# Reordering of the Vector engine's weight sums and activation-sum splits at the start of each FFN input stage

A Trainium2 kernel in raw Bass, reviewed for correctness before it was run.

## The reference

~~~python
import jax, jax.numpy as jnp
from jax import lax
import numpy as np
D_MODEL = 2048
BATCH = 1
SEQ = 256
DEPTH = 1
HEAD_DIM = 128
MIX_WIDTH = D_MODEL
A_WIDTH = MIX_WIDTH // 2
B_WIDTH = MIX_WIDTH - A_WIDTH
A_HEADS = A_WIDTH // HEAD_DIM
B_SUB_DIM = HEAD_DIM // 2
B_HEADS = B_WIDTH // (2 * B_SUB_DIM)
B_VDIM = 2 * B_SUB_DIM
IN_WIDTH = 3 * A_WIDTH + 3 * B_WIDTH
D_FF = 5632
ROPE_THETA = 500000.0
ROPE_FRACTION = 4
DILATED_PATTERNS = ((128, 1), (512, 4), (2048, 16))
Q_BLOCK = 128
EPS = 1e-6
kernel_name = "hybrid_dilated_diff_macaron_block"
def rms_norm(x, g):
    x32 = x.astype(jnp.float32)
    y = x32 * lax.rsqrt(jnp.mean(x32 * x32, axis=-1, keepdims=True) + EPS)
    return (y * g.astype(jnp.float32)).astype(x.dtype)
def swiglu_ffn(x, g, w_in, w_out):
    h = rms_norm(x, g)
    gate, up = jnp.split(h @ w_in, 2, axis=-1)
    return (jax.nn.silu(gate) * up) @ w_out
def partial_rope(x):
    S, hd = x.shape[1], x.shape[-1]
    rd = hd // ROPE_FRACTION
    half = rd // 2
    inv = ROPE_THETA ** (-jnp.arange(0, rd, 2, dtype=jnp.float32) / rd)
    ang = jnp.arange(S, dtype=jnp.float32)[:, None] * inv[None, :]
    bshape = (S,) + (1,) * (x.ndim - 3) + (half,)
    cos = jnp.cos(ang).reshape(bshape).astype(x.dtype)
    sin = jnp.sin(ang).reshape(bshape).astype(x.dtype)
    x1, x2, xp = x[..., :half], x[..., half:rd], x[..., rd:]
    return jnp.concatenate([x1 * cos - x2 * sin, x2 * cos + x1 * sin, xp], axis=-1)
def dilated_offsets():
    offs = []
    for window, dil in DILATED_PATTERNS:
        half = window // (2 * dil)
        offs.append(dil * jnp.arange(-half, half + 1, dtype=jnp.int32))
    return offs
def dilated_mixture_attention(q, k, v):
    B, H, S, hd = q.shape
    scale = hd ** -0.5
    offsets = dilated_offsets()
    def block(i):
        start = i * Q_BLOCK
        qb = lax.dynamic_slice_in_dim(q, start, Q_BLOCK, axis=2)
        pos = start + jnp.arange(Q_BLOCK, dtype=jnp.int32)
        outs, lses = [], []
        for offs in offsets:
            kpos = pos[:, None] + offs[None, :]
            valid = (kpos >= 0) & (kpos < S)
            idx = jnp.clip(kpos, 0, S - 1)
            kg = k[:, :, idx]
            vg = v[:, :, idx]
            s = jnp.einsum('bhqd,bhqkd->bhqk', qb, kg).astype(jnp.float32) * scale
            s = jnp.where(valid[None, None], s, -jnp.inf)
            lse = jax.nn.logsumexp(s, axis=-1)
            p = jnp.exp(s - lse[..., None])
            outs.append(jnp.einsum('bhqk,bhqkd->bhqd', p.astype(v.dtype), vg))
            lses.append(lse)
        o = jnp.stack(outs, axis=3)
        w = jax.nn.softmax(jnp.stack(lses, axis=-1), axis=-1)
        return jnp.einsum('bhqg,bhqgd->bhqd', w.astype(v.dtype), o)
    out = lax.map(block, jnp.arange(S // Q_BLOCK))
    return out.transpose(1, 2, 0, 3, 4).reshape(B, H, S, hd)
def differential_attention(q, k, v, lam):
    B, H, S = q.shape[:3]
    scale = q.shape[-1] ** -0.5
    def block(i):
        qb = lax.dynamic_slice_in_dim(q, i * Q_BLOCK, Q_BLOCK, axis=2)
        s = jnp.einsum('bhqcd,bhkcd->bhcqk', qb, k).astype(jnp.float32) * scale
        p = jax.nn.softmax(s, axis=-1)
        a = p[:, :, 0] - lam * p[:, :, 1]
        return jnp.einsum('bhqk,bhkd->bhqd', a.astype(v.dtype), v)
    out = lax.map(block, jnp.arange(S // Q_BLOCK))
    return out.transpose(1, 2, 0, 3, 4).reshape(B, H, S, v.shape[-1])
def hybrid_layer(x, layer_idx, ffn1_norm, ffn1_w_in, ffn1_w_out, mix_norm, w_in,
                 a_q_norm, a_k_norm, b_q_norm, b_k_norm,
                 lambda_q1, lambda_k1, lambda_q2, lambda_k2,
                 a_out_norm, b_out_norm, w_out, ffn2_norm, ffn2_w_in, ffn2_w_out):
    B, S, _ = x.shape
    x = x + 0.5 * swiglu_ffn(x, ffn1_norm, ffn1_w_in, ffn1_w_out)
    h = rms_norm(x, mix_norm)
    proj = h @ w_in
    a_q, a_k, a_v, b_q, b_k, b_v = jnp.split(
        proj, np.cumsum([A_WIDTH] * 3 + [B_WIDTH] * 2).tolist(), axis=-1)
    a_q = partial_rope(rms_norm(a_q.reshape(B, S, A_HEADS, HEAD_DIM), a_q_norm))
    a_k = partial_rope(rms_norm(a_k.reshape(B, S, A_HEADS, HEAD_DIM), a_k_norm))
    a_v = a_v.reshape(B, S, A_HEADS, HEAD_DIM)
    a_o = dilated_mixture_attention(a_q.transpose(0, 2, 1, 3), a_k.transpose(0, 2, 1, 3),
                                    a_v.transpose(0, 2, 1, 3))
    a_o = rms_norm(a_o, a_out_norm)
    b_q = partial_rope(rms_norm(b_q.reshape(B, S, B_HEADS, 2, B_SUB_DIM), b_q_norm))
    b_k = partial_rope(rms_norm(b_k.reshape(B, S, B_HEADS, 2, B_SUB_DIM), b_k_norm))
    b_v = b_v.reshape(B, S, B_HEADS, B_VDIM)
    lambda_init = 0.8 - 0.6 * float(np.exp(-0.3 * layer_idx))
    lam = (jnp.exp(jnp.sum(lambda_q1.astype(jnp.float32) * lambda_k1.astype(jnp.float32)))
           - jnp.exp(jnp.sum(lambda_q2.astype(jnp.float32) * lambda_k2.astype(jnp.float32)))
           + lambda_init)
    b_o = differential_attention(b_q.transpose(0, 2, 1, 3, 4), b_k.transpose(0, 2, 1, 3, 4),
                                 b_v.transpose(0, 2, 1, 3), lam)
    b_o = rms_norm(b_o, b_out_norm) * (1.0 - lambda_init)
    mixed = jnp.concatenate([a_o.transpose(0, 2, 1, 3).reshape(B, S, A_WIDTH),
                             b_o.transpose(0, 2, 1, 3).reshape(B, S, B_WIDTH)], axis=-1)
    x = x + mixed @ w_out
    x = x + 0.5 * swiglu_ffn(x, ffn2_norm, ffn2_w_in, ffn2_w_out)
    return x
def setup_inputs(seed: int = 0) -> dict:
    key = jax.random.key(seed)
    ks = jax.random.split(key, 20)
    f32 = jnp.float32
    def nrm(k, shape, scale):
        return jax.random.normal(k, shape, f32) * scale
    def gain(k, shape):
        return 1.0 + 0.02 * jax.random.normal(k, shape, f32)
    return {
        "x": jax.random.normal(ks[0], (BATCH, SEQ, D_MODEL), f32),
        "ffn1_norm": gain(ks[1], (DEPTH, D_MODEL)),
        "ffn1_w_in": nrm(ks[2], (DEPTH, D_MODEL, 2 * D_FF), D_MODEL ** -0.5),
        "ffn1_w_out": nrm(ks[3], (DEPTH, D_FF, D_MODEL), D_FF ** -0.5),
        "mix_norm": gain(ks[4], (DEPTH, D_MODEL)),
        "w_in": nrm(ks[5], (DEPTH, D_MODEL, IN_WIDTH), D_MODEL ** -0.5),
        "a_q_norm": gain(ks[6], (DEPTH, HEAD_DIM)),
        "a_k_norm": gain(ks[7], (DEPTH, HEAD_DIM)),
        "b_q_norm": gain(ks[8], (DEPTH, B_SUB_DIM)),
        "b_k_norm": gain(ks[9], (DEPTH, B_SUB_DIM)),
        "lambda_q1": nrm(ks[10], (DEPTH, B_SUB_DIM), 0.1),
        "lambda_k1": nrm(ks[11], (DEPTH, B_SUB_DIM), 0.1),
        "lambda_q2": nrm(ks[12], (DEPTH, B_SUB_DIM), 0.1),
        "lambda_k2": nrm(ks[13], (DEPTH, B_SUB_DIM), 0.1),
        "a_out_norm": gain(ks[14], (DEPTH, HEAD_DIM)),
        "b_out_norm": gain(ks[15], (DEPTH, B_VDIM)),
        "w_out": nrm(ks[16], (DEPTH, MIX_WIDTH, D_MODEL), MIX_WIDTH ** -0.5),
        "ffn2_norm": gain(ks[17], (DEPTH, D_MODEL)),
        "ffn2_w_in": nrm(ks[18], (DEPTH, D_MODEL, 2 * D_FF), D_MODEL ** -0.5),
        "ffn2_w_out": nrm(ks[19], (DEPTH, D_FF, D_MODEL), D_FF ** -0.5),
    }
def reference(x, ffn1_norm, ffn1_w_in, ffn1_w_out, mix_norm, w_in,
              a_q_norm, a_k_norm, b_q_norm, b_k_norm,
              lambda_q1, lambda_k1, lambda_q2, lambda_k2,
              a_out_norm, b_out_norm, w_out, ffn2_norm, ffn2_w_in, ffn2_w_out):
    for l in range(DEPTH):
        x = hybrid_layer(x, l, ffn1_norm[l], ffn1_w_in[l], ffn1_w_out[l], mix_norm[l], w_in[l],
                         a_q_norm[l], a_k_norm[l], b_q_norm[l], b_k_norm[l],
                         lambda_q1[l], lambda_k1[l], lambda_q2[l], lambda_k2[l],
                         a_out_norm[l], b_out_norm[l], w_out[l],
                         ffn2_norm[l], ffn2_w_in[l], ffn2_w_out[l])
    return x
_drawn_inputs = setup_inputs
def setup_inputs(seed=0):
    import zlib
    import numpy as np
    out = dict(_drawn_inputs(seed))
    spreads = {}
    factors = {'ffn1_norm': 4.724,
     'a_q_norm': 5.378,
     'a_k_norm': 5.477,
     'b_q_norm': 6.316,
     'b_k_norm': 5.483,
     'lambda_q1': 200.0,
     'a_out_norm': 99.676,
     'b_out_norm': 123.568,
     'ffn2_norm': 26.12,
     'lambda_q2': 59.568,
     'lambda_k2': 26.12}
    for name, (base, spread) in spreads.items():
        noise = np.random.default_rng([zlib.crc32(name.encode()), seed]).standard_normal(out[name].shape)
        drawn = base * np.exp(spread * noise) if base else spread * noise
        out[name] = __import__('jax').numpy.asarray(drawn.astype(out[name].dtype))
    for name, factor in factors.items():
        out[name] = (out[name] * factor).astype(out[name].dtype)
    return out
~~~

## The kernel before

This version passed the check below.

Parts that the change does not touch are left out, as marked.

~~~python
from contextlib import ExitStack
import numpy as np
import concourse.bass as bass
from concourse import mybir
ALU = mybir.AluOpType
ACT = mybir.ActivationFunctionType
F32 = mybir.dt.float32
F32R = mybir.dt.float32r
I32 = mybir.dt.int32
AX_X = mybir.AxisListType.X
P = 128
SEQ = 256
TT = SEQ // P
D = 2048
FF = 5632
HD = 128
SUB = 64
NC = 512
KT = 4
KD = D // P
KF = FF // P
EPS = 1e-6
ROPE_THETA = 500000.0
PATTERNS = ((128, 1), (512, 4), (2048, 16))
SCALE_A = HD ** -0.5
SCALE_B = SUB ** -0.5
LAMBDA_INIT = 0.8 - 0.6 * float(np.exp(-0.3 * 0))
MASKED = -1e30
ROOT_MAGIC = 0x5F3759DF
RAW = 4
RING = 4
UK = 2
PARTS_D = [KT] * (KD // KT)
UNITS_D = 2 * len(PARTS_D)
FFN_ITERS = FF // NC
HEADS_C = NC // HD
GROUP_AT = (2, 3, 0, 1)
GROUPS = len(GROUP_AT)
KS = 6
K_PLAIN = KD - 2 * KS
IN_LOOPS = FFN_ITERS - 1
IN_FIRST = 14
FIRST_LOADS = ((0, 0, 0), (0, KT, 1), (0, 2 * KT, 2), (0, 3 * KT, 3), (1, KT, 0), (1, 2 * KT, RAW), (1, 3 * KT, RAW + 1),
               (1, 0, 3))
G0, U0, B11, B12, B21, B22, T1 = range(7)
PLAIN_SLOT = 3
PRODUCTS = {"P1": B11, "P5": T1, "P2": B21, "P6": T1, "P7": B12, "P3": B22, "P4": B21}
PLAIN = {"GA": (G0, 0, 2, 0), "GB": (G0, 2, 2, 2), "UB": (U0, 0, 2, 0), "UC": (U0, 2, 2, 2)}
IN_SUMS = 6
def loop_units(i):
    up = {"P1": ("UB",), "P5": ("UC",)}
    order = []
    for name in ("P1", "P5", "P2", "P6", "P7", "P3", "GA", "GB", "P4"):
        if name in PLAIN:
            order.append((i, name) + PLAIN[name][:3])
# ... lines 56 to 59 left out
IN_ORDER = [unit for i in range(IN_LOOPS) for unit in loop_units(i)]
IN_ORDER += [(IN_LOOPS - 1, plain) + PLAIN[plain][:3] for plain in ("UB", "UC")]
IN_UNITS = len(IN_ORDER)
FIRST = {}
LAST = {}
for v, (i, name, _, _, _) in enumerate(IN_ORDER):
    FIRST.setdefault((i, name), v)
    LAST[i, name] = v
assert KS == KT + UK and K_PLAIN == KT
B_GROUPS = 2
HEADS = GROUPS * HEADS_C
B_HEADS = B_GROUPS * HEADS_C
SEG = 3 * len(PARTS_D)
S_BLOCKS = (2, 5, 8, 10)
ENDS = (7, 9)
OUT_FIRST = 8
Q1, Q2, X1, Q5, X2, Q3, Q6, Q7, X3, X4, X5, Q4, X6, X7, X8 = range(15)
SHORT_Q4, SHORT_X4 = 9, 10
LONG, SHORT = 15, 11
TSLOT = RAW
LONG_RAW = ((0, 0, 0), (0, 2, 0), (2, 0, 0), (TSLOT, 0, 1), (2, 2, 0), (1, 2, 0), (TSLOT, 0, 3), (1, 0, 2), (3, 0, 0),
            (3, 2, 0), (2, 0, 0), (0, 2, 4), (2, 2, 0), (3, 0, 0), (3, 2, 0))
SHORT_RAW = LONG_RAW[:X3] + ((3, 0, 0), (TSLOT, 0, 4), (3, 2, 0))
PERIODS = ((0, 0, (3, 4)), (0, 1, (6, 7)), (0, 2, (9, 10)), (1, 0, (0, 1)), (1, 1, (3,)), (1, 2, (4,)), (1, 3, (6,)))
N_LONG = 4
OUT_ENDS = OUT_FIRST + N_LONG * LONG + (len(PERIODS) - N_LONG) * SHORT
OUT_UNITS = OUT_ENDS + 8
END_SLOTS = (2, 0, 1, 3)
OUT_LANDED = [2 + len(PERIODS)] * 2 + [2 + len(PERIODS) + N_LONG] * 2
SUMS = IN_SUMS * IN_LOOPS + 4 * len(PERIODS)
ROUNDS = FFN_ITERS
S_GROUPS = 1 + len(S_BLOCKS)
# ... lines 92 to 104 left out
PROJ_ORDER = [(c, j) for j in range(3) for c in (0, 1)] + [(2, 0), (2, 1), (2, 2), (0, 3), (1, 3), (2, 3)] + [(3, j) for j in range(4)]
PROJ_BANK = (0, 1, 2, 1)
IN_LANDED = [2, 1, 1, 2 + 2 * IN_LOOPS]
LANDED = np.cumsum([[0] * RAW, IN_LANDED, OUT_LANDED, [GROUPS * SEG // RAW] * RAW, [len(PARTS_D)] * RAW,
                    IN_LANDED, OUT_LANDED], axis=0).tolist()
UNITS_IN = IN_FIRST + IN_UNITS
UNIT = np.cumsum([0, UNITS_IN, OUT_UNITS, 2 * GROUPS * SEG, 8 * len(PARTS_D), UNITS_IN, OUT_UNITS]).tolist()
READS = np.cumsum([[0, 0, 0], [1, 0, 0], [2, 2, 0], [6, 6, 0], [1, 2, 1], [1, 0, 0], [2, 2, 0]], axis=0).tolist()
IN1, OUT1, QKV, PROJ, IN2, OUT2 = range(6)
ROWS = np.cumsum([0, 4, FFN_ITERS, 4, 4, 4, FFN_ITERS]).tolist()
R_NORM1, R_FFN1, R_NORMX, R_MIX, R_NORM2, R_FFN2 = range(6)
UNREADY = 4
TAIL = (0, 1, 1, 1, 1, 1, 2, 1, 1, 1, 1, 1, 1, 1, 2)
assert len(TAIL) == SEG + 3 and sum(TAIL) <= 2 * PROJ_ORDER.index((0, 3))
assert sum(TAIL[:SEG - 1]) <= 2 * PROJ_ORDER.index((2, 0))
XG_TURN = {21: 0, 24: 1, 27: 2}
XG_UPDATE = {23: 0, 25: 1, 27: 2, 35: 3}
XG_SQUARE = {24: 0, 26: 1, 29: 2}
# ... lines 123 to 134 left out
N_ROPE = 2 * TT * 16 + 2 * TT * 8
N_CONST = P + TT * SEQ + N_ROPE
def hybrid_layer_kernel(nc, x, ffn1_norm, ffn1_w_in, ffn1_w_out, mix_norm, w_in, a_q_norm, a_k_norm, b_q_norm,
# ... lines 138 to 143 left out
    with ExitStack() as ctx:
        def sb(name, shape, dt=F32, stack=ctx):
            return stack.enter_context(nc.sbuf_tensor(name, shape, dt))
        def sem(name):
            return ctx.enter_context(nc.semaphore(name))
# ... lines 149 to 172 left out
        with ExitStack() as loaded:
            w_raw = sb("w_raw", [P, RAW, KT, NC], F32, loaded)
        with ExitStack() as sums:
            b_12 = sb("b_12", [P, KS, NC], F32, sums)
            b_22 = sb("b_22", [P, KS, NC], F32, sums)
            sb("w_plain", [P, KT, NC], F32, sums)
            t_1 = sb("t_1", [P, KS, NC], F32, sums)
            b_11 = sb("b_11", [P, KS, NC], F32, sums)
            b_21 = sb("b_21", [P, KS, NC], F32, sums)
            s_hi = sb("s_hi", [P, 4, KT, P], F32R, sums)
            s_lo_more = sb("s_lo_more", [P, 4, KS - KT, P], F32R, sums)
            act_raw = sb("act_raw", [P, IN_LOOPS * KT, SEQ], F32, sums)
        sb("w_room", [P, RAW, KT, NC])
        with ExitStack() as hidden:
# ... lines 187 to 222 left out
        acc = [ctx.enter_context(nc.psum_tensor(f"acc{i}", [P, TT, NC], F32)) for i in range(2)]
        turn = [ctx.enter_context(nc.psum_tensor(f"turn{i}", [P, TT * NC], F32)) for i in range(2)]
# ... lines 225 to 278 left out
        s_ready = sem("s_ready")
        sum_ready = sem("sum_ready")
        full_sum_landed = [sem(f"full_sum_landed{h}") for h in range(2)]
        part_sum_landed = [sem(f"part_sum_landed{n}") for n in (3, 2)]
# ... lines 283 to 341 left out
        def _(sp):
# ... lines 343 to 371 left out
            def load_loop(src, s_in, i):
                later = i + 1 < IN_LOOPS
                if later:
                    if i == 0:
                        sp.wait_ge(sum_ready, (SUMS if s_in == IN2 else 0) + 2)
                    load_in(src, s_in, i + 1, B11, LAST[i, "P1"])
                load_in(src, s_in, i, G0, LAST[i - 1, "UC"])
                if later:
                    load_in(src, s_in, i + 1, B12, LAST[i, "P7"])
# ... lines 381 to 389 left out
            def ffn(w1, w2, s_in, s_out, gain):
# ... lines 391 to 396 left out
                down = tiled(w2)
                for slot, user in ((0, "P7"), (1, "P3"), (2, "P3"), (3, "UC")):
                    load(down, slot // 2 * NC, slot % 2 * KT, KT, slot,
                         UNIT[s_in] + IN_FIRST + LAST[IN_LOOPS - 1, user] + 1)
# ... lines 401 to 420 left out
                for m in range(N_LONG, len(PERIODS)):
# ... lines 422 to 425 left out
                    load(down, a, k, KT, 2, at + X2 + 1)
                    sp.wait_ge(sum_ready, SUMS * n + IN_SUMS * IN_LOOPS + 4 * (m + 1))
                    load(down, a, j, KT, 0)
                    load(down, b, k if ending else j, KT, 1, at + Q7 + 1)
# ... lines 430 to 491 left out
        def _(pe):
# ... lines 493 to 543 left out
            def plain_unit(s_in, i, name, bank, stop=False):
                u = UNIT[s_in] + IN_FIRST + FIRST[i, name]
                slot = u % RING
                k0 = PLAIN[name][3]
# ... lines 548 to 560 left out
            def form(s_in, i, name, lhs, o, start, stop):
                for v in range(FIRST[i, name], LAST[i, name] + 1):
                    u = UNIT[s_in] + IN_FIRST + v
                    slot = u % RING
# ... lines 565 to 635 left out
            def hidden(s_in, i, r0, n):
# ... lines 637 to 642 left out
                if done:
                    pe.wait_ge(c22_seeded, done)
                plain_unit(s_in, i - 1, "UB", 1)
                pe.wait_ge(s_ready, S_GROUPS * n + 1)
                form(s_in, i, "P5", sum_of(1), partial[1], True, True)
                plain_unit(s_in, i - 1, "UC", 1, True)
                pe.wait_ge(p1_seeded, done + 1)
                form(s_in, i, "P2", block_of(1, 0), banks[0][:, 0, :], False, False)
                turn_rows(r0 + i, 0, splits(r0), None, r0 + i)
                form(s_in, i, "P6", sum_of(2), partial[0], False, True)
                pe.wait_ge(turn_hi, r0 + i + 1)
                form(s_in, i, "P7", sum_of(3), product[6], True, True)
# ... lines 655 to 660 left out
            def hidden_last(s_in, n):
                pe.wait_ge(c22_seeded, IN_LOOPS * (n + 1))
                for name in ("UB", "UC"):
                    plain_unit(s_in, IN_LOOPS - 1, name, 1, name == "UC")
            def out_form(u, lhs, o, start, stop):
                slot = u % RING
# ... lines 667 to 841 left out
            ffn(IN1, OUT1, ROWS[R_FFN1], 0, False)
            for g in range(GROUPS):
                for j in range(SEG):
                    q = 3 * g + j // 4
                    if j % 4 == 0:
                        bank_wait(QKV, q % 2, q // 2)
                    chunk(PARTS_D, UNIT[QKV] + 8 * q, range(2 * (j % 4), 2 * (j % 4) + 2), h, q % 2,
                          ROWS[R_NORMX] if q == 0 else None)
                    if g == 0 and j == 1:
                        turn_rows(ROWS[R_NORMX] + 3, xg_at[3], splits(ROWS[R_NORMX] + 2))
                    if g:
                        attention_step(SEG * (g - 1) + j)
            for s, n, count in tail():
                for m in range(count):
                    project(n + m)
                attention_step(s)
            for n in range(sum(TAIL), 2 * len(PROJ_ORDER)):
                project(n)
                if n in XG_TURN:
                    c = XG_TURN[n]
                    turn_rows(ROWS[R_NORM2] + c, xg_at[c], splits(ROWS[R_NORM2] + c), 0)
            ffn(IN2, OUT2, ROWS[R_FFN2], 1, True)
        @block.scalar
        def _(act):
            def split_hi(stage, first, last, parts):
                for v in range(first, last):
                    u = UNIT[stage] + v
                    count = unit_k(parts, v % (2 * len(parts)))[1]
                    slot = FIRST_LOADS[v // 2][2] if stage in (IN1, IN2) else v // 2 % RAW
                    if slot < RAW:
                        act.wait_ge(raw_landed[slot], (LANDED[stage][slot] + v // 2 // RAW + 1) * 16)
                    else:
                        act.wait_ge(first_landed[slot - RAW], 16 * (2 if stage == IN2 else 1))
                    if u >= RING:
                        act.wait_ge(units_used, u - RING + 1)
                    k0 = v % 2 * UK
                    nc.scalar.activation(w_hi[:, u % RING, 0:count, :], first_raw(slot)[:, k0:k0 + count, :],
                                         ACT.Copy).then_inc(hi_ready, 1)
            def split_in_hi(s_in, n, first, last):
                for v in range(first, last):
                    i, name, piece, k0, count = IN_ORDER[v]
                    u = UNIT[s_in] + IN_FIRST + v
                    sums, done = SUMS * n + IN_SUMS * i, IN_LOOPS * n + i + 1
                    if name == "P5":
                        act.wait_ge(sum_ready, sums + (2 if k0 else 1))
                    elif name == "P7" and k0 == KT:
                        act.wait_ge(part_sum_landed[0], 16 * done)
                    elif name == "P7":
                        act.wait_ge(sum_ready, sums + (4 if k0 else 3))
                    elif name == "P6" and k0 == KT:
                        act.wait_ge(part_sum_landed[1], 16 * done)
                    elif name == "P6":
                        act.wait_ge(sum_ready, sums + (6 if k0 else 5))
                    elif name == "P4":
                        act.wait_ge(full_sum_landed[k0 // KT], 16 * done)
                    elif piece < B11:
                        act.wait_ge(raw_landed[PLAIN_SLOT], (LANDED[s_in][PLAIN_SLOT] + 2 * i + (3 if piece == G0 else 4)) * 16)
                    else:
                        act.wait_ge(block_landed[piece - B11], 16 * done)
                    act.wait_ge(units_used, u - RING + 1)
                    nc.scalar.activation(w_hi[:, u % RING, 0:count, :], in_raw(piece)[:, k0:k0 + count, :],
                                         ACT.Copy).then_inc(hi_ready, 1)
            def split_out_hi(s_out, n, first, last):
                for v in range(first, last):
                    u = UNIT[s_out] + v
                    slot, k0, landed, made = out_source(v)
                    if made:
                        act.wait_ge(sum_ready, SUMS * n + IN_SUMS * IN_LOOPS + made)
                    else:
                        act.wait_ge(raw_landed[slot], (LANDED[s_out][slot] + landed) * 16)
                    act.wait_ge(units_used, u - RING + 1)
                    src = t_raw if slot == TSLOT else w_raw[:, slot, k0:k0 + UK, :]
                    nc.scalar.activation(w_hi[:, u % RING, :, :], src, ACT.Copy).then_inc(hi_ready, 1)
            def turn_split_hi(r, dst, k, pair):
                act.wait_ge(rows_turned, r + 1)
                nc.scalar.activation(dst[:, bass.ds(k, 4), :], turn4[pair], ACT.Copy).then_inc(turn_hi, 1)
            def scale_hi(c, ks, done):
                for k in ks:
                    s = nc.scalar.activation(h_hi[:, 4 * c + k, :], turn4[xg_at[c]][:, k, :], ACT.Copy,
                                             scale=norm_col[:, 4 * c + k:4 * c + k + 1])
                s.then_inc(done, 1)
            def scale_norm(c):
                act.wait_ge(rows_turned, c + 1)
                scale_hi(c, range(4), turn_hi)
            def square_x(n, c):
                for t in range(TT):
                    before = 2 * (4 * n + c) + t
                    if before:
                        act.wait_ge(x_squared, before)
                    nc.scalar.activation(dump[:, :], x_sb[:, t, c * NC:(c + 1) * NC],
                                         ACT.Square, accum_out=sumsq[:, t, c:c + 1]).then_inc(x_squared, 1)
            def seed_p1(s_in, n, i):
                if i:
                    act.wait_ge(gated, IN_LOOPS * n + i)
                else:
                    act.wait_ge(bank_free[0], READS[s_in][0] + 1)
                act.wait_ge(units_used, UNIT[s_in] + IN_FIRST + LAST[i, "P1"] + 1)
                nc.scalar.activation(acc[0][:, 0, :], partial[0], ACT.Copy).then_inc(p1_seeded, 1)
            def copy_u2(s_in, n, i):
                act.wait_ge(units_used, UNIT[s_in] + IN_FIRST + LAST[i, "P6"] + 1)
                nc.scalar.activation(rows[:, 0, 0, :], partial[0], ACT.Copy).then_inc(u2_copied, 1)
            def seed_u3(n, i):
# ... lines 944 to 961 left out
            def copy_m1(s_out, n, p, m):
                if p:
                    act.wait_ge(s_ready, S_GROUPS * (n + 1))
                else:
                    act.wait_ge(sum_ready, SUMS * n + IN_SUMS * IN_LOOPS + 4 * (m + 1))
                act.wait_ge(units_used, UNIT[s_out] + period_at(m) + Q1 + 1)
                nc.scalar.activation(rows[:, p, 0, :], product[1], ACT.Copy).then_inc(m1_copied, 1)
# ... lines 969 to 975 left out
            def hidden(s_in, s_out, i, r0, n):
                ending = i == IN_LOOPS - 1
                split_in_hi(s_in, n, LAST[i - 1, "P4"] + 5 if i else RING, LAST[i, "P1"] + 5)
                seed_p1(s_in, n, i)
                split_in_hi(s_in, n, LAST[i, "P1"] + 5, FIRST[i, "P6"] + 3)
                copy_act(i, r0)
                split_in_hi(s_in, n, FIRST[i, "P6"] + 3, LAST[i, "P6"] + 4)
                copy_u2(s_in, n, i)
                split_in_hi(s_in, n, LAST[i, "P6"] + 4, LAST[i, "P7"] + 5)
                seed_u3(n, i)
                if not ending:
                    split_in_hi(s_in, n, LAST[i, "P7"] + 5, LAST[i, "P4"] + 5)
                    silu(s_in, n, i)
                    return
                split_in_hi(s_in, n, LAST[i, "P7"] + 5, LAST[i, "UB"] + 1)
                round_act(0)
                split_in_hi(s_in, n, FIRST[i, "UC"], LAST[i, "UC"] + 1)
                split_out_hi(s_out, n, 0, 1)
                silu(s_in, n, i)
# ... lines 995 to 1223 left out
        def _(dve):
            chain = [0]
            def link(ins):
                chain[0] += 1
                ins.then_inc(dve_chain, 1)
                dve.wait_ge(dve_chain, chain[0])
            def split_lo(stage, first, last, parts):
                for v in range(first, last):
                    count = unit_k(parts, v % (2 * len(parts)))[1]
# ... lines 1233 to 1236 left out
                    nc.vector.tensor_tensor(w_lo[:, slot, 0:count, :], first_raw(raw)[:, k0:k0 + count, :],
                                            w_hi[:, slot, 0:count, :].bitcast(F32),
                                            ALU.subtract).then_inc(lo_ready, 1)
            def split_in_lo(s_in, first, last):
                for v in range(first, last):
                    _, _, piece, k0, count = IN_ORDER[v]
# ... lines 1243 to 1254 left out
            def weight_sum(o, a, b, op):
                nc.vector.tensor_tensor(o, a, b, op).then_inc(sum_ready, 1)
            def turn_split_lo(r, dst_hi, dst_lo, k, pair):
                dve.wait_ge(turn_hi, r + 1)
# ... lines 1259 to 1300 left out
            def round_act(n, j):
                dve.wait_ge(act_hi_ready, ROUNDS * n + j + 1)
                if j:
                    dve.wait_ge(act_ready, ROUNDS * n + j)
                k = slice(KT * j, KT * (j + 1))
                src = act_raw[:, k, :] if j < IN_LOOPS else act_last
                nc.vector.tensor_tensor(act_lo[:, k, :], src, act_hi[:, k, :].bitcast(F32),
                                        ALU.subtract).then_inc(act_ready, 1)
            def first_sum(s_in, n, i, k0, k1):
                done = IN_LOOPS * n + i
                dve.wait_ge(lo_ready, UNIT[s_in] + IN_FIRST + (LAST[i - 1, "P6"] + 1 if i else 0))
                dve.wait_ge(block_landed[B11 - B11], 16 * (done + 1))
                dve.wait_ge(block_landed[B12 - B11], 16 * (done + 1))
                if done:
                    dve.wait_ge(full_sum_landed[0], 16 * done)
                    if k1 > KT:
                        dve.wait_ge(full_sum_landed[1], 16 * done)
                weight_sum(t_1[:, k0:k1, :], b_12[:, k0:k1, :], b_11[:, k0:k1, :], ALU.add)
            def third_sum(n, i, k0, k1):
                dve.wait_ge(block_landed[B22 - B11], 16 * (IN_LOOPS * n + i + 1))
                dve.wait_ge(sum_ready, SUMS * n + IN_SUMS * i + 2)
                weight_sum(b_12[:, k0:k1, :], b_22[:, k0:k1, :], b_12[:, k0:k1, :], ALU.add)
            def second_sum(s_in, i, k0, k1):
                dve.wait_ge(lo_ready, UNIT[s_in] + IN_FIRST + LAST[i, "P5"] + 1)
                weight_sum(t_1[:, k0:k1, :], b_22[:, k0:k1, :], t_1[:, k0:k1, :], ALU.add)
            def seed_c12(n, i):
                dve.wait_ge(rows_ready, ROWS[R_FFN2 if n else R_FFN1] + i + 1 - UNREADY)
                dve.wait_ge(u2_copied, IN_LOOPS * n + i + 1)
                nc.vector.tensor_tensor(acc[1][:, 0, :], partial[1], rows[:, 0, 0, :],
                                        ALU.subtract).then_inc(c12_seeded, 1)
            def make_u3(s_in, n, i):
                dve.wait_ge(units_used, UNIT[s_in] + IN_FIRST + LAST[i, "P7"] + 1)
                add(rows[:, 0, 1, :], product[6], rows[:, 0, 0, :]).then_inc(u3_made, 1)
            def seed_c22(n, i):
                dve.wait_ge(u3_made, IN_LOOPS * n + i + 1)
                nc.vector.tensor_tensor(acc[1][:, 1, :], partial[1], rows[:, 0, 1, :],
                                        ALU.subtract).then_inc(c22_seeded, 1)
            def gate(s_in, n, i):
                dve.wait_ge(units_used, UNIT[s_in] + IN_FIRST + LAST[i, "UC"] + 1)
                if i < 0:
                    dve.wait_ge(bank_free[0], READS[s_in][0] + 1)
                else:
                    dve.wait_ge(gated, IN_LOOPS * n + i + 1)
                nc.vector.tensor_tensor(rows[:, 0, :, :], rows[:, 0, :, :], acc[1][:, :, :],
                                        ALU.mult).then_inc(rows_ready, 1)
            def hidden(s_in, i, n):
                if i:
                    split_in_lo(s_in, LAST[i - 1, "P4"] + 1, FIRST[i - 1, "UB"])
                third_sum(n, i, 0, UK)
                split_in_lo(s_in, FIRST[i - 1, "UB"], LAST[i - 1, "UB"] + 1)
                third_sum(n, i, UK, KT)
                split_in_lo(s_in, FIRST[i, "P5"], LAST[i, "P5"] + 2)
                second_sum(s_in, i, 0, UK)
                split_in_lo(s_in, LAST[i, "P5"] + 2, LAST[i, "P5"] + 3)
                second_sum(s_in, i, UK, KT)
                split_in_lo(s_in, LAST[i, "P5"] + 3, LAST[i - 1, "UC"] + 4)
                gate(s_in, n, i - 1)
                split_in_lo(s_in, LAST[i - 1, "UC"] + 4, LAST[i, "P6"] + 4)
                seed_c12(n, i)
                split_in_lo(s_in, LAST[i, "P6"] + 4, LAST[i, "P7"] + 3)
                make_u3(s_in, n, i)
                split_in_lo(s_in, LAST[i, "P7"] + 3, LAST[i, "GB"] + 1)
                seed_c22(n, i)
                if i + 1 < IN_LOOPS:
                    first_sum(s_in, n, i + 1, 0, UK)
                split_in_lo(s_in, FIRST[i, "P4"], LAST[i, "P4"])
                if i + 1 < IN_LOOPS:
                    first_sum(s_in, n, i + 1, UK, KS)
                split_in_lo(s_in, LAST[i, "P4"], LAST[i, "P4"] + 1)
            def hidden_last(s_in, s_out, n):
                i = IN_LOOPS - 1
                split_in_lo(s_in, FIRST[i, "UB"], LAST[i, "UB"] + 1)
                round_act(n, 0)
                split_in_lo(s_in, FIRST[i, "UC"], LAST[i, "UC"] + 1)
                split_out_lo(s_out, 0, 3)
                gate(s_in, n, i)
                round_act(n, 1)
                split_out_lo(s_out, 3, 4)
            def activation_wide(first, last):
                to, k = slice(KS * first, KS * last), slice(K_PLAIN + KS * first, K_PLAIN + KS * last)
                link(nc.vector.tensor_tensor(wide[:, to, :], h_hi[:, k, :].bitcast(F32), h_lo[:, k, :].bitcast(F32),
                                             ALU.add))
                return [wide[:, KS * half:KS * (half + 1), t * P:(t + 1) * P] for half in range(2) for t in range(TT)]
            def signed_sums(raw, a_11, a_21, a_12, a_22):
                link(nc.vector.tensor_tensor(raw[:, 0], a_21, a_22, ALU.subtract))
                nc.vector.tensor_tensor(raw[:, 2], a_11, a_21, ALU.subtract)
                link(nc.vector.tensor_tensor(raw[:, 1], raw[:, 0], a_11, ALU.subtract))
                nc.vector.tensor_tensor(raw[:, 3], a_12, raw[:, 1], ALU.add).then_inc(s_raw_ready, 1)
            def activation_sums(raw, a_11, a_21, a_12, a_22):
                link(nc.vector.tensor_tensor(raw[:, 0], a_22, a_21, ALU.add))
                nc.vector.tensor_tensor(raw[:, 2], a_11, a_21, ALU.subtract)
                link(nc.vector.tensor_tensor(raw[:, 1], raw[:, 0], a_11, ALU.subtract))
                nc.vector.tensor_tensor(raw[:, 3], a_12, raw[:, 1], ALU.subtract).then_inc(s_raw_ready, 1)
            def out_sums(n, g):
                if g:
                    dve.wait_ge(s_ready, S_GROUPS * n + 1 + g)
                else:
                    dve.wait_ge(rows_ready, ROWS[R_FFN2 if n else R_FFN1] + FFN_ITERS - UNREADY)
                k0 = KT * S_BLOCKS[g]
                src = act_raw[:, k0:k0 + KT, :] if S_BLOCKS[g] < IN_LOOPS else act_last
                activation_sums(s_out_raw, *(src[:, UK * half:UK * (half + 1), t * P:(t + 1) * P]
                                             for half in range(2) for t in range(TT)))
            def split_out_sums(n, g):
                dve.wait_ge(s_hi_ready, S_GROUPS * n + 2 + g)
                k = slice(4 * g, 4 * g + 4)
                nc.vector.tensor_tensor(h_lo[:, k, :], s_out_rows, h_hi[:, k, :].bitcast(F32),
                                        ALU.subtract).then_inc(s_ready, 1)
            def split_sums(n):
                dve.wait_ge(s_hi_ready, S_GROUPS * n + 1)
                nc.vector.tensor_tensor(s_lo[:, :, :, :], s_raw[:, :, 0:KT, :], s_hi[:, :, :, :].bitcast(F32), ALU.subtract)
                nc.vector.tensor_tensor(s_lo_more[:, :, :, :], s_raw[:, :, KT:KS, :], s_hi_more[:, :, :, :].bitcast(F32),
                                        ALU.subtract).then_inc(s_ready, 1)
            def update_x(stage, c, units):
                dve.wait_ge(units_used, UNIT[stage] + units)
                bank = place(stage, c)[0]
                for t in range(TT):
                    o = x_sb[:, t, c * NC:(c + 1) * NC]
                    by = 1.0 if stage == PROJ else half_rstd[:, t:t + 1]
                    s = nc.vector.scalar_tensor_tensor(o, banks[bank][:, t, :], by, o, ALU.mult, ALU.add)
                s.then_inc(bank_free[bank], 1)
                wait_read(dve, stage, c)
            def ffn(s_in, s_out, r0, n, final):
                if n == 0:
                    split_lo(s_in, 5, 6, PARTS_D)
                    scale_norm(3)
                    split_lo(s_in, 6, 7, PARTS_D)
                    dve.wait_ge(turn_split, 3)
                    activation_wide(0, 1)
                    split_lo(s_in, 7, 8, PARTS_D)
                    dve.wait_ge(turn_split, 4)
                    blocks = activation_wide(1, 2)
                    split_lo(s_in, 8, 10, PARTS_D)
                    signed_sums(s_raw, *blocks)
                    split_lo(s_in, 10, 11, PARTS_D)
                    norm_factor(2 * n)
                    split_lo(s_in, 11, 14, PARTS_D)
                    split_sums(n)
                else:
                    split_lo(s_in, 4, 8, PARTS_D)
                    turn_split_lo(r0 - 1, h_hi, h_lo, 12, 0)
                    norm_factor(2 * n)
                    split_lo(s_in, 8, 10, PARTS_D)
                    blocks = activation_wide(0, 2)
                    split_lo(s_in, 10, 11, PARTS_D)
                    signed_sums(s_raw, *blocks)
                    split_lo(s_in, 11, 12, PARTS_D)
                    split_sums(n)
                    split_lo(s_in, 12, 14, PARTS_D)
                split_in_lo(s_in, 0, 3)
                first_sum(s_in, n, 0, 0, UK)
                first_sum(s_in, n, 0, UK, KS)
                for i in range(IN_LOOPS):
                    hidden(s_in, i, n)
                    if n == 0 and i == 0:
                        lambda_sums()
                hidden_last(s_in, s_out, n)
                down(s_out, r0, n, final)
            def last_update(stage, c):
                bank = place(stage, c)[0]
                for t in range(TT):
                    if t == 0:
                        dve.wait_ge(first_half, 1)
                    else:
                        dve.wait_ge(units_used, UNIT[stage] + OUT_UNITS)
                    o = x_sb[:, t, c * NC:(c + 1) * NC]
                    nc.vector.scalar_tensor_tensor(o, banks[bank][:, t, :], half_rstd[:, t:t + 1], o,
                                                   ALU.mult, ALU.add).then_inc(last_rows, 1)
            def begin_products(s_out, n, m, x1):
                u0, at = period_at(m), UNIT[s_out] + period_at(m)
                made = SUMS * n + IN_SUMS * IN_LOOPS + 4 * m
                b_11, b_12, b_22 = w_raw[:, 0, 0:UK, :], w_raw[:, 1, 0:UK, :], w_raw[:, 1, UK:KT, :]
                split_out_lo(s_out, u0 + Q1, u0 + Q2)
                dve.wait_ge(raw_landed[0], 16 * (LANDED[s_out][0] + 2 + m))
                dve.wait_ge(raw_landed[1], 16 * (LANDED[s_out][1] + 2 + m))
                if m > N_LONG:
                    dve.wait_ge(lo_ready, at - SHORT + SHORT_Q4 + 1)
                weight_sum(t_raw, b_12, b_11, ALU.subtract)
                split_out_lo(s_out, u0 + Q2, u0 + X1)
                x1()
                split_out_lo(s_out, u0 + X1, u0 + Q5)
                if m == N_LONG - 1:
                    update_x(s_out, 1, u0)
                split_out_lo(s_out, u0 + Q5, u0 + Q3)
                dve.wait_ge(sum_ready, made + 1)
                weight_sum(b_12, b_22, b_12, ALU.subtract)
                dve.wait_ge(lo_ready, at + Q5 + 1)
                weight_sum(t_raw, b_22, t_raw, ALU.subtract)
                split_out_lo(s_out, u0 + Q3, u0 + X3)
                dve.wait_ge(sum_ready, made + 3)
            def long_period(s_out, n, m, x1, x5, x6, x7, x8):
                u0, at = period_at(m), UNIT[s_out] + period_at(m)
                b_21 = w_raw[:, 0, UK:KT, :]
                begin_products(s_out, n, m, x1)
                dve.wait_ge(lo_ready, at + Q2 + 1)
                weight_sum(b_21, b_21, t_raw, ALU.subtract)
                split_out_lo(s_out, u0 + X3, u0 + X5)
                x5()
                split_out_lo(s_out, u0 + X5, u0 + X6)
                x6()
                split_out_lo(s_out, u0 + X6, u0 + X7)
# ... lines 1501 to 1512 left out
            def down(s_out, r0, n, final):
# ... lines 1514 to 1572 left out
                if not final:
# ... lines 1574 to 1583 left out
                    split_out_lo(s_out, OUT_ENDS + 7, OUT_UNITS)
                    split_lo(QKV, 0, 3, PARTS_D)
                    turn_split_lo(r + 2, h_hi, h_lo, 8, xg_at[2])
                    split_lo(QKV, 3, 4, PARTS_D)
                    update_x(s_out, 3, OUT_UNITS)
                    gain_x(r + 3, 3, r + 2)
# ... lines 1590 to 1692 left out
            scale_lo(0, range(2, 4), turn_split)
            split_lo(IN1, 1, 2, PARTS_D)
            dve.wait_ge(c1_half_hi, 1)
            scale_lo(1, range(2), c1_half_split)
            split_lo(IN1, 2, 4, PARTS_D)
            dve.wait_ge(turn_hi, 2)
            scale_lo(1, range(2, 4), turn_split)
            split_lo(IN1, 4, 5, PARTS_D)
            scale_norm(2)
            ffn(IN1, OUT1, ROWS[R_FFN1], 0, False)
            for g in range(GROUPS):
                for j in range(SEG):
# ... lines 1705 to 1709 left out
                    v = 2 * (SEG * g + j) + 4
                    split_lo(QKV, v, v + 1, PARTS_D)
                    if s >= 0:
                        attention_late(s)
                    split_lo(QKV, v + 1, v + 2, PARTS_D)
                    if g == 0 and j == 1:
                        turn_split_lo(ROWS[R_NORMX] + 3, h_hi, h_lo, 12, xg_at[3])
# ... lines 1717 to 1721 left out
            for s, n, count in tail():
# ... lines 1723 to 1725 left out
                attention_late(s - 1)
                split_lo(PROJ, n + 4, n + count + 4, PARTS_D)
            turn_mixed(SEG * GROUPS + 2)
            for v in range(sum(TAIL) + 4, 2 * len(PROJ_ORDER) + 4):
                split_lo(PROJ, v, v + 1, PARTS_D)
                if v in XG_UPDATE:
                    c = XG_UPDATE[v]
# ... lines 1733 to 1742 left out
        def _(pool):
# ... lines 1744 to 1748 left out
            def full_sums(s_in, n):
                for i in range(IN_LOOPS):
                    done = IN_LOOPS * n + i
                    pool.wait_ge(block_landed[B22 - B11], 16 * (done + 1))
                    pool.wait_ge(sum_ready, SUMS * n + IN_SUMS * i + 2)
                    nc.gpsimd.dma_start(b_12[:, KT:KS, :], b_22[:, KT:KS, :],
                                        accum_op=ALU.add).then_inc(part_sum_landed[0], 16)
# ... lines 1756 to 1758 left out
                    pool.wait_ge(lo_ready, UNIT[s_in] + IN_FIRST + LAST[i, "P2"] + 1)
                    pool.wait_ge(sum_ready, SUMS * n + IN_SUMS * (i + 1))
                    nc.gpsimd.dma_start(b_21[:, 0:KT, :], t_1[:, 0:KT, :],
                                        accum_op=ALU.add).then_inc(full_sum_landed[0], 16)
# ... lines 1763 to 1802 left out
_INS = ["x", "ffn1_norm", "ffn1_w_in", "ffn1_w_out", "mix_norm", "w_in", "a_q_norm", "a_k_norm", "b_q_norm",
        "b_k_norm", "lambda_q1", "lambda_k1", "lambda_q2", "lambda_k2", "a_out_norm", "b_out_norm", "w_out",
        "ffn2_norm", "ffn2_w_in", "ffn2_w_out"]
def kernel(**inputs):
# ... lines 1807 to 1811 left out
    args = [nc.dram_tensor(n, a.shape, mybir.dt.from_np(a.dtype), kind="ExternalInput").ap()
            for n, a in arrays.items()]
    out = nc.dram_tensor("out_y", (1, SEQ, D), F32, kind="ExternalOutput").ap()
# ... lines 1815 to 1818 left out
~~~

## The change

On the first trip of the FFN input loop the Vector engine should not sit in front of PE work that is already possible. The change makes the first weight sums right after the last plain splits and moves `split_sums` to just before P5, its first consumer. For `i == 0` it also makes the sum for P6 (`second_sum`) before the sum for P7 (`third_sum`), which matches the order in which the products are formed. The Scalar engine's `sum_ready` thresholds for P6 and P7 are exchanged on that trip to match.

~~~diff
--- before.py
+++ after.py
@@ -886,13 +886,13 @@
                         act.wait_ge(sum_ready, sums + (2 if k0 else 1))
                     elif name == "P7" and k0 == KT:
                         act.wait_ge(part_sum_landed[0], 16 * done)
                     elif name == "P7":
-                        act.wait_ge(sum_ready, sums + (4 if k0 else 3))
+                        act.wait_ge(sum_ready, sums + (4 if k0 else 3) + (2 if i == 0 else 0))
                     elif name == "P6" and k0 == KT:
                         act.wait_ge(part_sum_landed[1], 16 * done)
                     elif name == "P6":
-                        act.wait_ge(sum_ready, sums + (6 if k0 else 5))
+                        act.wait_ge(sum_ready, sums + (6 if k0 else 5) - (2 if i == 0 else 0))
                     elif name == "P4":
                         act.wait_ge(full_sum_landed[k0 // KT], 16 * done)
                     elif piece < B11:
                         act.wait_ge(raw_landed[PLAIN_SLOT], (LANDED[s_in][PLAIN_SLOT] + 2 * i + (3 if piece == G0 else 4)) * 16)
@@ -1345,18 +1345,26 @@
                                         ALU.mult).then_inc(rows_ready, 1)
             def hidden(s_in, i, n):
                 if i:
                     split_in_lo(s_in, LAST[i - 1, "P4"] + 1, FIRST[i - 1, "UB"])
-                third_sum(n, i, 0, UK)
-                split_in_lo(s_in, FIRST[i - 1, "UB"], LAST[i - 1, "UB"] + 1)
-                third_sum(n, i, UK, KT)
+                    third_sum(n, i, 0, UK)
+                    split_in_lo(s_in, FIRST[i - 1, "UB"], LAST[i - 1, "UB"] + 1)
+                    third_sum(n, i, UK, KT)
+                else:
+                    split_in_lo(s_in, FIRST[i - 1, "UB"], LAST[i - 1, "UB"] + 1)
+                    split_sums(n)
                 split_in_lo(s_in, FIRST[i, "P5"], LAST[i, "P5"] + 2)
                 second_sum(s_in, i, 0, UK)
                 split_in_lo(s_in, LAST[i, "P5"] + 2, LAST[i, "P5"] + 3)
                 second_sum(s_in, i, UK, KT)
                 split_in_lo(s_in, LAST[i, "P5"] + 3, LAST[i - 1, "UC"] + 4)
+                if i == 0:
+                    third_sum(n, i, 0, UK)
                 gate(s_in, n, i - 1)
-                split_in_lo(s_in, LAST[i - 1, "UC"] + 4, LAST[i, "P6"] + 4)
+                split_in_lo(s_in, LAST[i - 1, "UC"] + 4, FIRST[i, "P6"] + 1)
+                if i == 0:
+                    third_sum(n, i, UK, KT)
+                split_in_lo(s_in, FIRST[i, "P6"] + 1, LAST[i, "P6"] + 4)
                 seed_c12(n, i)
                 split_in_lo(s_in, LAST[i, "P6"] + 4, LAST[i, "P7"] + 3)
                 make_u3(s_in, n, i)
                 split_in_lo(s_in, LAST[i, "P7"] + 3, LAST[i, "GB"] + 1)
@@ -1433,23 +1441,20 @@
                     signed_sums(s_raw, *blocks)
                     split_lo(s_in, 10, 11, PARTS_D)
                     norm_factor(2 * n)
                     split_lo(s_in, 11, 14, PARTS_D)
-                    split_sums(n)
                 else:
                     split_lo(s_in, 4, 8, PARTS_D)
                     turn_split_lo(r0 - 1, h_hi, h_lo, 12, 0)
                     norm_factor(2 * n)
                     split_lo(s_in, 8, 10, PARTS_D)
                     blocks = activation_wide(0, 2)
                     split_lo(s_in, 10, 11, PARTS_D)
                     signed_sums(s_raw, *blocks)
-                    split_lo(s_in, 11, 12, PARTS_D)
-                    split_sums(n)
-                    split_lo(s_in, 12, 14, PARTS_D)
-                split_in_lo(s_in, 0, 3)
+                    split_lo(s_in, 11, 14, PARTS_D)
                 first_sum(s_in, n, 0, 0, UK)
                 first_sum(s_in, n, 0, UK, KS)
+                split_in_lo(s_in, 0, 3)
                 for i in range(IN_LOOPS):
                     hidden(s_in, i, n)
                     if n == 0 and i == 0:
                         lambda_sums()
~~~

## The check

The check is the build for the chip, then a run in the instruction-level simulator with its race detector on. The run must end, and the outputs must be finite and agree with the reference within bounds. The ways it can end:

A. it passes
B. a data race: two accesses to the same memory (SBUF, PSUM or DRAM) that nothing orders, a PSUM bank conflict among them
C. a semaphore race: a wait that different increments can meet, or an increment or clear that is not ordered with a wait and can change what the wait sees
D. deadlock or hang: instructions wait on each other for ever, whether the build finds the cycle, the simulator stops, or the run times out
E. NaN or inf turns up in an output or on the way
F. wrong values: finite, but they differ from the reference by more than the check allows
G. a read of memory that was never written or still holds another tile's data, or an access out of bounds
H. the build refuses the kernel: no space, an operand or instruction that the hardware rules do not allow, or a check of the builder such as low-precision accumulation
I. the chip stops the program with an error

## The review, before the run

**Unit numbers for i = 0.** The visible split ranges imply this order: P1 0-2, UB 3, P5 4-6, UC 7, P2 8-10, P6 11-13, P7 14-16, P3 17-19, GA 20, GB 21, P4 22-24. The new DVE ranges are 0-2, 3, 4-7, 8, 9-10, 11, 12-16. They are contiguous and nothing is split twice.

**`sum_ready` counts.** At i = 0 the increments are now first_sum 1 and 2, second_sum 3 and 4, third_sum 5 and 6. ACT waits for 3/4 on P6 (`(6 if k0 else 5) - 2`) and 5/6 on P7 (`(4 if k0 else 3) + 2`). The total stays at six, so later trips and `SUMS` keep their bases. The Pool wait `IN_SUMS * (i + 1)` still implies that both second sums are done. All increments come from DVE in order, so no threshold can be met by the wrong sum.

**`b_22`, the least trusted place.** SP loads `b_22` by DMA, and completion is signalled on `block_landed[B22 - B11]`. On DVE only `third_sum` waits for it: `dve.wait_ge(block_landed[B22 - B11], 16 * (IN_LOOPS * n + i + 1))`. `second_sum` also reads `b_22[:, k0:k1, :]`, but its only wait is `lo_ready` for the last P5 unit. Before the change that was enough, because `third_sum` always ran earlier on the same engine. For `i == 0` both `second_sum` calls now precede the first `third_sum`.

Other paths that could order the DMA before that read:
- `first_sum` waits for B11 and B12 only. Its `full_sum_landed` waits are for 16 * done, so for n = 1 they cover the previous ten loads and not the eleventh.
- DVE has seen ACT through unit 7 at the first `second_sum` and through unit 8 at the other. P5 waits on `sum_ready` 1/2, UC on `raw_landed`, P2 on `block_landed` of B21. None of these waits for B22.
- Pool does wait for B22, but its result returns through `part_sum_landed`. ACT takes that at units 13 and 16, after both second sums.
- ACT's own B22 wait is at P3, unit 17.
- Sharing a queue with B12 or B21 does not help the first `second_sum`. The Trainium skill's page "DMA: Bandwidth & Descriptors" says that completion on an issuing engine is not FIFO and only a DMA's full semaphore count shows that its data landed.

So the DMA write of `b_22[:, 0:UK, :]` and the DVE read in the first `second_sum` have no order between them, at i = 0 of both FFNs. The block is 128 × 6 × 512 × 4 bytes, 1.5 MiB, about 4 µs at HBM rate. It may well land in time, so the values could be right, but the ordering is still absent. If it lands late, the bytes are old `w_raw` data, finite and wrong: `b_12`, `b_22` and `w_plain` together are as large as the `w_raw` they overlay.

**`t_1` and `b_12`.** `second_sum` overwrites `t_1[0:KT]` after the P5 lo splits, which follow the hi splits. `third_sum` still waits for `sum_ready` base + 2, so `first_sum` has finished reading `b_12`. Pool touches only `KT:KS` of `b_12`, disjoint from the columns that `third_sum` writes. Safe.

**`split_sums` move.** PE waits `s_ready` before P5, unit 4. DVE issues `split_sums` after lo unit 3, which needs nothing from P5. No cycle. The storage of `s_raw` is not shown. If it shared bytes with `t_1`, the earlier `first_sum` would damage it; no visible line suggests this.

**Deadlock.** `first_sum` before units 0-2 needs the 14 first-stage lo splits and two loads, and for n = 1 also the `full_sum_landed` counts of the first FFN. Hi of unit 8 needs unit 4 used, which needs `s_ready`, already issued. Units 11-13 need sums 3/4 and Pool's P5-gated DMA. Unit 14 needs sum 5, issued before `gate`; unit 15 needs sum 6, issued after lo unit 11. `gate` waits for unit 7 used. All can be reached.

**Shapes, dtypes, PSUM, numerics.** The same instructions run on the same operands. Addition order per tensor and bank use are unchanged.

Chances: A 7%, B 84%, C 1%, D 2%, E 1%, F 3%, G 1%, H 0.5%, I 0.5%.

Forecast: B

## The result

The version failed with a data race.

~~~text
RaceCondition: Single-core race (core 0)
READ(b_22) without proper synchronization with prior op WRITE(b_22) that updates block_landed3 to 16, but this READ only waited on block_landed3 >= 0. The prior op is SDMA packets on HWDGE queue of SP (qSPDynamicHW) engines 0,1,2,3,4,5,6,7,8,9,10,11,12,13,14,15 (#17 on engine 0).
Prior Instruction I-73 :  SP DMACopy wait:S[lo_ready]>=6 out=[dt.float32@b_22_set:[[3072, 128], [512, 6], [1, 512]]] in=[dt.float32@in_ffn1_w_in_set+14424064:[[11264, 128], [1441792, 6], [1, 512]]] queue=qSPDynamicHW mode=Copy oob_is_err=True cce_op=AluOpType.bypass single_packet=False ant_dge_precooked=True  update:S[block_landed3]+=16
Current Instruction I-14500 : DVE TensorTensor wait:S[lo_ready]>=21 out=[dt.float32@t_1_set:[[3072, 128], [1, 1024]]] in=[dt.float32@b_22_set:[[3072, 128], [1, 1024]], dt.float32@t_1_set:[[3072, 128], [1, 1024]]] op=AluOpType.add  update:S[sum_ready]++1
~~~

## The repair

A later version passed the same check. Against the failing version:

~~~diff
--- before.py
+++ after.py
@@ -1314,19 +1314,20 @@
                 if done:
                     dve.wait_ge(full_sum_landed[0], 16 * done)
                     if k1 > KT:
                         dve.wait_ge(full_sum_landed[1], 16 * done)
                 weight_sum(t_1[:, k0:k1, :], b_12[:, k0:k1, :], b_11[:, k0:k1, :], ALU.add)
             def third_sum(n, i, k0, k1):
                 dve.wait_ge(block_landed[B22 - B11], 16 * (IN_LOOPS * n + i + 1))
                 dve.wait_ge(sum_ready, SUMS * n + IN_SUMS * i + 2)
                 weight_sum(b_12[:, k0:k1, :], b_22[:, k0:k1, :], b_12[:, k0:k1, :], ALU.add)
-            def second_sum(s_in, i, k0, k1):
+            def second_sum(s_in, n, i, k0, k1):
+                dve.wait_ge(block_landed[B22 - B11], 16 * (IN_LOOPS * n + i + 1))
                 dve.wait_ge(lo_ready, UNIT[s_in] + IN_FIRST + LAST[i, "P5"] + 1)
                 weight_sum(t_1[:, k0:k1, :], b_22[:, k0:k1, :], t_1[:, k0:k1, :], ALU.add)
             def seed_c12(n, i):
                 dve.wait_ge(rows_ready, ROWS[R_FFN2 if n else R_FFN1] + i + 1 - UNREADY)
                 dve.wait_ge(u2_copied, IN_LOOPS * n + i + 1)
                 nc.vector.tensor_tensor(acc[1][:, 0, :], partial[1], rows[:, 0, 0, :],
                                         ALU.subtract).then_inc(c12_seeded, 1)
             def make_u3(s_in, n, i):
                 dve.wait_ge(units_used, UNIT[s_in] + IN_FIRST + LAST[i, "P7"] + 1)
@@ -1347,21 +1348,21 @@
                 if i:
                     split_in_lo(s_in, LAST[i - 1, "P4"] + 1, FIRST[i - 1, "UB"])
                     third_sum(n, i, 0, UK)
                     split_in_lo(s_in, FIRST[i - 1, "UB"], LAST[i - 1, "UB"] + 1)
                     third_sum(n, i, UK, KT)
                 else:
                     split_in_lo(s_in, FIRST[i - 1, "UB"], LAST[i - 1, "UB"] + 1)
                     split_sums(n)
                 split_in_lo(s_in, FIRST[i, "P5"], LAST[i, "P5"] + 2)
-                second_sum(s_in, i, 0, UK)
+                second_sum(s_in, n, i, 0, UK)
                 split_in_lo(s_in, LAST[i, "P5"] + 2, LAST[i, "P5"] + 3)
-                second_sum(s_in, i, UK, KT)
+                second_sum(s_in, n, i, UK, KT)
                 split_in_lo(s_in, LAST[i, "P5"] + 3, LAST[i - 1, "UC"] + 4)
                 if i == 0:
                     third_sum(n, i, 0, UK)
                 gate(s_in, n, i - 1)
                 split_in_lo(s_in, LAST[i - 1, "UC"] + 4, FIRST[i, "P6"] + 1)
                 if i == 0:
                     third_sum(n, i, UK, KT)
                 split_in_lo(s_in, FIRST[i, "P6"] + 1, LAST[i, "P6"] + 4)
                 seed_c12(n, i)
~~~

## Why

**The fault.** Two of the DVE's weight-sum functions read `b_22`, and in the failing version only one of them waits for its load. `third_sum` begins with `dve.wait_ge(block_landed[B22 - B11], 16 * (IN_LOOPS * n + i + 1))`. `second_sum` waits only for its own engine's splits: `dve.wait_ge(lo_ready, UNIT[s_in] + IN_FIRST + LAST[i, "P5"] + 1)`.

Before the change, `third_sum(n, i, 0, UK)` stood ahead of `second_sum(s_in, i, 0, UK)` in every trip. The DVE had therefore already passed the B22 wait when it reached `second_sum`, which was covered without a wait of its own. For `i == 0` the change moves both `third_sum` calls behind both `second_sum` calls, and that cover is gone.

**How the message arises.**
- With `G0, U0, B11, B12, B21, B22, T1 = range(7)`, `B22 - B11` is 5 - 2 = 3, which fits the name `block_landed3`.
- The write is a 128 × 6 × 512 load into `b_22` on the SP queue. It raises that semaphore to 16, so it is the first B22 load.
- The read has out and in1 on `t_1`, in0 on `b_22`, 1024 elements per partition (`UK` × `NC` = 2 × 512) and an increment of `sum_ready`. That is `second_sum`.
- Its `lo_ready` wait is 21. `UNIT[IN1]` is 0, `IN_FIRST` is 14, and the last P5 unit is 6, so 0 + 14 + 6 + 1 = 21. This is `n = 0`, `i = 0`.
- `block_landed3 >= 0` says that no path, direct or through another engine, had brought the DVE past the load's completion.

**The repair.** `second_sum` takes `n` and waits on `block_landed[B22 - B11]` for `16 * (IN_LOOPS * n + i + 1)`, the threshold `third_sum` uses. For the reported instruction it is 16, the load's full increment. This is a cure: the read cannot start until the data has landed. The other edited lines, the two calls, only pass `n`. In trips with `i > 0` the new wait adds nothing, because `third_sum` still runs first there.

The exchanged P6 and P7 thresholds on ACT, the move of `split_sums` and the earlier `first_sum` are all kept in the repaired version, which passed. They have nothing to do with the fault.

**Not settled.** Both `second_sum` calls carry the same wait. The message prints an offset for the load's source and none for `b_22` or `t_1`, which fits the first half (`k0` = 0). By the code the same gap exists at `i == 0` of the second FFN, with threshold 16 × 11 = 176, but the run stopped at the first. Whether the values read were stale in that run is not shown.

## On a chip

It could do harm on a chip: if the load is still in flight when the DVE starts `second_sum`, `t_1` gets sums made from whatever those bytes held before, and P6 is wrong without any error. This rests on the code and on the Trainium skill's "DMA: Bandwidth & Descriptors", by which only the full semaphore count shows that a transfer has landed. How often the load would really be late is not shown; the load's own printed wait is `lo_ready` >= 6 and the read's is 21.

## The review in hindsight

The review was right, in letter and in place. The deciding step was to set the two weight sums that read `b_22` side by side and ask which one carries the wait: "only `third_sum` waits for it", while `second_sum`'s "only wait is `lo_ready` for the last P5 unit".

It then closed the indirect paths one at a time: `first_sum`, the ACT waits up to unit 7, and Pool's `part_sum_landed`. For the first `second_sum` the tool's `block_landed3 >= 0` agrees that none of them carries the order. Of the review's unit table, the end of P5 at unit 6 is confirmed by the wait value 21. The claim that the second FFN has the same gap follows from the code but was not reached by the run.

## What to carry to other kernels

When operations on one engine change places, list for each one the waits it used to inherit from those that ran before it, and check which of them it still has. A read of a DMA destination is safe behind the load's full completion count, waited for either in its own function or in something that surely precedes it in every trip. Look hardest at a first trip that has been given its own order, because later trips can keep the old cover and look correct. A wait placed in each reader costs one line and does not rely on another reader having run first; check as well that the load it waits for does not itself depend on work placed behind that wait.
